# A change to a kernel

A Trainium2 kernel in Tile. Each change is traced through the code before it is run; then its result is given, and at the end why.

## The inputs

From the reference program:

~~~python
D_MODEL = 1024
BATCH = 1
SEQ = 256
DEPTH = 2
GRID_W = 64
CTX_LEN = 256
HEAD_DIM = 64
Q_BLOCK = 128
D_FF = 2816
N_MOD = 9
ROPE_BASE = 10000.0
EPS = 1e-6
NEG = -1e30
A_HEADS = 8
A_KV_HEADS = 2
A_WINDOW = 128
B_HEADS = 4
B_V_DIM = 2 * HEAD_DIM
C_HEADS = 8
C_Q_RANK = 768
C_KV_RANK = 256
C_NOPE = 64
C_ROPE = 32
C_V = 64
D_HEADS = 8
D_WIN_ROWS = 8
D_WIN_COLS = 16
N_EVEN = (DEPTH + 1) // 2
N_ODD = DEPTH // 2
AB_SPLITS = (A_HEADS * HEAD_DIM, B_HEADS * 2 * HEAD_DIM, A_KV_HEADS * HEAD_DIM, A_KV_HEADS * HEAD_DIM, B_HEADS * 2 * HEAD_DIM, B_HEADS * B_V_DIM)
AB_Q_WIDTH = AB_SPLITS[0] + AB_SPLITS[1]
AB_IN = sum(AB_SPLITS)
AB_OUT = A_HEADS * HEAD_DIM + B_HEADS * B_V_DIM
CD_SPLITS = (C_Q_RANK, D_HEADS * HEAD_DIM, C_KV_RANK + C_ROPE, D_HEADS * HEAD_DIM, D_HEADS * HEAD_DIM)
CD_Q_WIDTH = CD_SPLITS[0] + CD_SPLITS[1]
CD_IN = sum(CD_SPLITS)
CD_OUT = C_HEADS * C_V + D_HEADS * HEAD_DIM
kernel_name = "hybrid_dit_window_diff_mla_natten_macaron"
~~~

The reference program's inputs, by name, type and shape:

~~~text
x: float32 [1, 256, 1024]
c: float32 [1, 1024]
ctx: float32 [1, 256, 1024]
c_ctx: float32 [1024]
w_mod: float32 [2, 1024, 9216]
b_mod: float32 [2, 9216]
ffn1_w_gate: float32 [2, 1024, 2816]
ffn1_w_up: float32 [2, 1024, 2816]
ffn1_w_down: float32 [2, 2816, 1024]
ffn2_w_gate: float32 [2, 1024, 2816]
ffn2_w_up: float32 [2, 1024, 2816]
ffn2_w_down: float32 [2, 2816, 1024]
ab_w_in: float32 [1, 1024, 2304]
ab_w_out: float32 [1, 1024, 1024]
a_q_norm: float32 [1, 64]
a_k_norm: float32 [1, 64]
a_sink: float32 [1, 8]
b_q_norm: float32 [1, 64]
b_k_norm: float32 [1, 64]
b_lambda_q1: float32 [1, 64]
b_lambda_k1: float32 [1, 64]
b_lambda_q2: float32 [1, 64]
b_lambda_k2: float32 [1, 64]
b_sub_norm: float32 [1, 128]
cd_w_in: float32 [1, 1024, 2592]
cd_w_out: float32 [1, 1024, 1024]
c_q_a_norm: float32 [1, 768]
c_kv_a_norm: float32 [1, 256]
c_w_uq: float32 [1, 768, 768]
c_w_ukv: float32 [1, 256, 1024]
c_q_nope_norm: float32 [1, 64]
c_q_rope_norm: float32 [1, 32]
c_k_nope_norm: float32 [1, 64]
c_k_rope_norm: float32 [1, 32]
d_q_norm: float32 [1, 64]
d_k_norm: float32 [1, 64]
d_rpb: float32 [1, 8, 15, 31]
~~~

## The kernel

This version passes the check below. Parts that the changes do not touch are left out, as marked.

~~~python
import math
from contextlib import ExitStack
import concourse.bass as bass
import concourse.tile as tile
from concourse import mybir
from concourse._compat import with_exitstack
F32 = mybir.dt.float32
R32 = mybir.dt.float32r
I32 = mybir.dt.int32
AF = mybir.ActivationFunctionType
ALU = mybir.AluOpType
AX = mybir.AxisListType
PSUM = bass.MemoryType.PSUM
P = 128
D = 1024
KC = 8
SEQ = 256
NTOK = 512
NF = 22
HD = 64
EPS = 1e-6
NEG = -1e30
HALF = (slice(0, 256), slice(256, 512))
LAM_INIT = 0.8 - 0.6 * math.exp(-0.3 * 0)
SHARED = {"gqn": "gaq", "gqr": "gak", "gkn": "gbq", "gkr": "gbk", "rqrc": "raqc",
          "rqrs": "raqs", "rkrc": "rakc", "rkrs": "raks", "krope": "rbqc", "cos32": "rbqs", "sin32": "rbkc",
          "cmask": "wmask"}
@with_exitstack
def tile_hybrid_dit(ctx: ExitStack, tc: tile.TileContext, I, out, dbg=None):
    nc = tc.nc
    V, S, T, Q = nc.vector, nc.scalar, nc.tensor, nc.sync
    cst = ctx.enter_context(tc.tile_pool(name="cst", bufs=1))
    xp = ctx.enter_context(tc.tile_pool(name="xp", bufs=8))
    hp = ctx.enter_context(tc.tile_pool(name="hp", bufs=8))
    rawp = ctx.enter_context(tc.tile_pool(name="rawp", bufs=3))
    hsp = ctx.enter_context(tc.tile_pool(name="hsp", bufs=4))
    wk = ctx.enter_context(tc.tile_pool(name="wk", bufs=4))
    prp = ctx.enter_context(tc.tile_pool(name="prp", bufs=6))
    small = ctx.enter_context(tc.tile_pool(name="small", bufs=4))
    actp = ctx.enter_context(tc.tile_pool(name="actp", bufs=12))
    otp = ctx.enter_context(tc.tile_pool(name="otp", bufs=4))
    ptp = ctx.enter_context(tc.tile_pool(name="ptp", bufs=4))
    psp = ctx.enter_context(tc.tile_pool(name="psp", bufs=3, space=PSUM))
    MAIN = ("mps", "gps", "dps", "ops", "pak", "paq", "pbk", "pbv", "pbq", "pckv", "pcq", "puq", "pukv",
            "pdk", "pdq", "pdv")
    def bank(name):
        if name.rstrip("01") in MAIN:
            return psp.tile([P, 512], F32, tag="mm", name=name)
        return psp.tile([P, 512], F32, tag="at", name=name, bufs=5)
    def w2(name):
        return wk.tile([P, 512], F32, tag="w2", name=name)
    def big(name):
        return actp.tile([P, 2, 512], R32, tag="act", name=name)
    def sml(n, name):
        return small.tile([P, n], F32, tag=f"s{n}", name=name)
    def mul(out_, a, b):
        V.tensor_tensor(out=out_, in0=a, in1=b, op=ALU.mult)
    def add(out_, a, b):
        V.tensor_tensor(out=out_, in0=a, in1=b, op=ALU.add)
    def split(h, l, src):
        S.activation(h, src, AF.Copy)
        V.tensor_tensor(out=l, in0=src, in1=h.bitcast(F32), op=ALU.subtract)
    def mm(ps, a, b, start, stop):
        T.matmul(ps, a, b, start=start, stop=stop)
    def mm3(ps, ah, al, bh, bl, start, stop):
        mm(ps, ah, bh, start, False)
        mm(ps, ah, bl, False, False)
        mm(ps, al, bh, False, stop)
    def rsqrt(dst, src, n, inv):
        xe, hi = sml(n, "xe"), sml(n, "hi")
        t = sml(n, "nt")
        V.tensor_scalar(out=xe, in0=src, scalar1=inv, scalar2=EPS, op0=ALU.mult, op1=ALU.add)
        V.tensor_scalar(out=hi.bitcast(I32), in0=xe.bitcast(I32), scalar1=1, scalar2=None,
                        op0=ALU.logical_shift_right)
        V.tensor_scalar(out=dst.bitcast(I32), in0=hi.bitcast(I32), scalar1=-1.0,
                        scalar2=float(0x5F3759DF), op0=ALU.mult, op1=ALU.add)
        for _ in range(3):
            V.scalar_tensor_tensor(out=t, in0=dst, scalar=-0.5, in1=dst, op0=ALU.mult, op1=ALU.mult)
            mul(t, t, xe)
            V.scalar_tensor_tensor(out=dst, in0=t, scalar=1.5, in1=dst, op0=ALU.add, op1=ALU.mult)
    def load_exp_tables():
        tc.keep_in_program_order(S.preload_act_table_set("natural_log_exp_and_others"))
    def rsqrt_act(dst, src, n, inv):
        xe, t = sml(n, "xe"), sml(n, "nt")
        V.tensor_scalar(out=xe, in0=src, scalar1=inv, scalar2=EPS, op0=ALU.mult, op1=ALU.add)
        S.activation(t, xe, AF.Ln)
        S.activation(dst, t, AF.Exp, scale=-0.5)
        V.scalar_tensor_tensor(out=t, in0=dst, scalar=-0.5, in1=dst, op0=ALU.mult, op1=ALU.mult)
        mul(t, t, xe)
        V.scalar_tensor_tensor(out=dst, in0=t, scalar=1.5, in1=dst, op0=ALU.add, op1=ALU.mult)
    def const(name, shape, src=None, dt=F32):
        t = cst.tile(shape, dt, tag=SHARED.get(name, name), name=name)
        if src is not None:
            Q.dma_start(out=t, in_=src)
        return t
    def bcast(src, n):
        return bass.AP(tensor=src.tensor, offset=src.offset, ap=[[0, P], [1, n]])
    cvec = const("cvec", [16, P])
    Q.dma_start(out=cvec[0:8], in_=I["c"].rearrange("o (k p) -> (o k) p", p=P))
    Q.dma_start(out=cvec[8:16], in_=I["c_ctx"].rearrange("(k p) -> k p", p=P))
    ident = const("ident", [P, P], I["k_ident"])
    ones = const("ones", [P, P])
    V.memset(ones, 1.0)
    cT = const("cT", [P, KC, 32])
    V.memset(cT, 0.0)
    bmod = const("bmod", [P, 256])
    V.memset(bmod, 0.0)
    modT = const("modT", [P, 2, 2, 9, KC])
    S.activation(cvec, cvec, AF.Silu)
    cps = bank("cps")
    T.transpose(cps[:, :16], cvec, ident[:16, :16])
    for v in range(2):
        V.tensor_copy(cT[:, :, v], cps[:, 8 * v:8 * v + 8])
    def mods(l, m):
        b = bmod
        for v in range(2):
            Q.dma_start(out=b.rearrange("(c r) f -> r c f", r=32)[v],
                        in_=I["b_mod"][l, m * D:(m + 1) * D].rearrange("(c f) -> c f", c=4))
        ps = bank("mps")
        for k in range(KC):
            raw = rawp.tile([P, 1024], F32, tag="raw", name="mraw")
            Q.dma_start(out=raw, in_=I["w_mod"][l, k * P:(k + 1) * P, m * D:(m + 1) * D])
            for c in range(4):
                T.matmul(ps[32 * c:32 * c + 32, :256], cT[:, k, :], raw[:, 256 * c:256 * c + 256],
                         start=(k == 0), stop=(k == KC - 1), tile_position=(0, 32 * c))
        st = w2("mst")[:, :256]
        add(st, ps[:, :256], b)
        pt = bank("mpt")
        for s in range(2):
            T.transpose(pt[:, s * P:(s + 1) * P], st[:, s * P:(s + 1) * P], ident)
        pv = pt[:, :256].rearrange("p (s c r) -> p c s r", s=2, r=32)
        for v in range(2):
            dst = modT[:, l, v, m, :].rearrange("p (c s) -> p c s", s=2)
            if m in (1, 4, 7):
                V.tensor_scalar(out=dst, in0=pv[:, :, :, v], scalar1=1.0, scalar2=None, op0=ALU.add)
            elif m in (2, 8):
                V.tensor_scalar(out=dst, in0=pv[:, :, :, v], scalar1=0.5, scalar2=None, op0=ALU.mult)
            else:
                V.tensor_copy(dst, pv[:, :, :, v])
    def wblock(parts, n):
        raw = rawp.tile([P, 1024], F32, tag="raw", name="raw")
        for dst, src in parts(raw):
            Q.dma_start(out=dst, in_=src)
        hs = hsp.tile([P, 2, 1024], R32, tag="hs", name="hs")
        split(hs[:, 0, :n], hs[:, 1, :n], raw[:, :n])
        return hs
    def wcols(w, k0, nk, c0, nw):
        src = w[k0 * P:(k0 + nk) * P, c0:c0 + nw].rearrange("(k p) f -> p k f", p=P)
        hs = wblock(lambda raw: [(raw[:, :nk * nw].rearrange("p (k f) -> p k f", k=nk), src)], nk * nw)
        return hs.rearrange("p s n -> p s n")[:, :, :nk * nw].rearrange("p s (k f) -> p s k f", k=nk)
    xT = [xp.tile([P, NTOK], F32, tag="xT", name=f"xT{k}") for k in range(KC)]
    ssum = const("ssum", [P, NTOK])
    hT = [None] * KC
    def residual(l, m, dc, ps, cols, final, only_lat=False):
        for v in range(2):
            a = max(cols.start, HALF[v].start)
            e = min(cols.stop, HALF[v].stop)
            if a >= e:
                continue
            V.scalar_tensor_tensor(out=xT[dc][:, a:e], in0=ps[:, a:e], scalar=modT[:, l, v, m, dc:dc + 1],
                                   in1=xT[dc][:, a:e], op0=ALU.mult, op1=ALU.add)
        if final:
            if dc == 0:
                S.activation(ssum[:, cols], xT[dc][:, cols], AF.Square)
            else:
                sq = w2("sq")
                S.activation(sq[:, cols], xT[dc][:, cols], AF.Square)
                add(ssum[:, cols], ssum[:, cols], sq[:, cols])
    def norm_half(l, m, v, rs=None):
        if m in (0, 3, 6) and v == 0:
            for k in range(KC):
                hT[k] = hp.tile([P, 2, NTOK], R32, tag="hT", name="hT")
        if rs is None:
            st = bank("nst")
            for b in range(2):
                tb = slice(HALF[v].start + b * P, HALF[v].start + (b + 1) * P)
                mm(st[:, b:b + 1], ssum[:, tb], ones[:, 0:1], True, True)
            rs = sml(2, "rs")
            (rsqrt if m == 0 else rsqrt_act)(rs, st[:, 0:2], 2, 1.0 / D)
        bc = bank("nbc")
        for b in range(2):
            dg = small.tile([P, P], F32, tag="dg", name="dg", bufs=2)
            V.tensor_scalar(out=dg, in0=ident, scalar1=rs[:, b:b + 1], scalar2=None, op0=ALU.mult)
            mm(bc[:, b * P:(b + 1) * P], ones, dg, True, True)
        for k in range(KC):
            t = prp.tile([P, 256], F32, tag="pr", name="nrm")
            sh = modT[:, l, v, m, k:k + 1]
            V.scalar_tensor_tensor(out=t, in0=xT[k][:, HALF[v]], scalar=modT[:, l, v, m + 1, k:k + 1],
                                   in1=bc[:, :256], op0=ALU.mult, op1=ALU.mult)
            S.activation(hT[k][:, 0, HALF[v]], t, AF.Identity, bias=sh)
            V.scalar_tensor_tensor(out=hT[k][:, 1, HALF[v]], in0=t, scalar=sh,
                                   in1=hT[k][:, 0, HALF[v]].bitcast(F32), op0=ALU.add, op1=ALU.subtract)
    def ffn(l, wg, wu, wd, m_gate, halves, after, hooks=()):
        ntok = 256 * len(halves)
        hooks = dict(hooks)
        def pair(fp, halved):
            tl = {}
            for nm, w in (("g", wg), ("u", wu)):
                ps2 = [bank(f"{nm}ps{i}") for i in range(2)]
                blks = [wcols(w, 4 * b, 4, 256 * fp, 256) for b in range(2)]
                tl[nm] = (ps2, blks)
            rng = [HALF[v] for v in halves] if halved else [slice(0, ntok)]
            for sl in rng:
                for nm in "gu":
                    ps2, blks = tl[nm]
                    for b in range(2):
                        for i in range(2):
                            for k in range(4):
                                kk = 4 * b + k
                                mm3(ps2[i][:, sl], blks[b][:, 0, k, P * i:P * i + P], blks[b][:, 1, k, P * i:P * i + P],
                                    hT[kk][:, 0, sl], hT[kk][:, 1, sl], kk == 0, kk == KC - 1)
            res = []
            for i in range(2):
                sg, af = w2("sg"), w2("af")
                fi = (f0 + 2 * fp + i) % 8
                pl, tg = {6: (ptp, "pt"), 7: (otp, "ot")}.get(fi, (actp, "act"))
                ah = pl.tile([P, 2, 512], R32, tag=tg, name="ah")
                S.activation(sg[:, :ntok], tl["g"][0][i][:, :ntok], AF.Silu)
                mul(af[:, :ntok], sg[:, :ntok], tl["u"][0][i][:, :ntok])
                split(ah[:, 0, :ntok], ah[:, 1, :ntok], af[:, :ntok])
                res.append(ah)
            return res
        f0 = 0
        for part, npair in enumerate((6, 5)):
            acts = []
            for fp in range(npair):
                acts += pair(f0 // 2 + fp, part == 0 and fp == 0)
                for h in hooks.get(f0 // 2 + fp, ()):
                    h()
            nf = 2 * npair
            last = part == 1
            for dp in range(4):
                blks = [wcols(wd, f0 + b, min(4, nf - b), 256 * dp, 256) for b in range(0, nf, 4)]
                ps2 = [bank(f"dps{i}") for i in range(2)]
                rng = [HALF[v] for v in halves] if last and dp == 3 and len(halves) > 1 else [slice(0, ntok)]
                for sl in rng:
                    for b in range(0, nf, 4):
                        for i in range(2):
                            for f in range(min(4, nf - b)):
                                mm3(ps2[i][:, sl], blks[b // 4][:, 0, f, P * i:P * i + P],
                                    blks[b // 4][:, 1, f, P * i:P * i + P],
                                    acts[b + f][:, 0, sl], acts[b + f][:, 1, sl], b + f == 0, b + f == nf - 1)
                    for i in range(2):
                        residual(l, m_gate, 2 * dp + i, ps2[i], sl, last and after is not None)
                        if last and after is None:
                            emit_out(2 * dp + i)
                    if last and dp == 3 and after is not None:
                        for v in halves:
                            if HALF[v].start >= sl.start and HALF[v].stop <= sl.stop:
                                after(v)
            f0 += nf
    outs = {}
    def emit_out(dc):
        if dc % 4 == 0:
            outs["t"] = [wk.tile([P, 512], F32, tag="w2", name=f"ot{b}") for b in range(2)]
        for b in range(2):
            pt = bank("otp")
            T.transpose(pt[:, :P], xT[dc][:, b * P:(b + 1) * P], ident)
            o = outs["t"][b][:, (dc % 4) * P:(dc % 4 + 1) * P]
            if b:
                S.copy(o, pt[:, :P])
            else:
                V.tensor_copy(o, pt[:, :P])
            if dc % 2 == 1:
                c0 = (dc % 4 - 1) * P
                Q.dma_start(out=out[b * P:(b + 1) * P, (dc - 1) * P:(dc + 1) * P],
                            in_=outs["t"][b][:, c0:c0 + 256])
    mods(0, 1)
    mods(0, 0)
    ss0 = const("ss0", [P, 4])
    xin = []
    for tb in range(4):
        t = actp.tile([P, D], F32, tag="act", name=f"xin{tb}")
        src = I["x"][0] if tb < 2 else I["ctx"][0]
        Q.dma_start(out=t, in_=src[(tb % 2) * P:(tb % 2 + 1) * P, :])
        xin.append(t)
        sqt = actp.tile([P, D], F32, tag="act", name=f"xsq{tb}")
        S.activation(sqt, t, AF.Square, accum_out=ss0[:, tb:tb + 1])
    rs0 = const("rs0", [P, 4])
    rsqrt(rs0, ss0, 4, 1.0 / D)
    for k in range(KC):
        ps = bank("xps")
        for tb in range(4):
            T.transpose(ps[:, tb * P:(tb + 1) * P], xin[tb][:, k * P:(k + 1) * P], ident)
        V.tensor_copy(xT[k], ps)
    for v in range(2):
        norm_half(0, 0, v, rs0[:, 2 * v:2 * v + 2])
    def dump(name, ap):
        if dbg is not None and name in dbg:
            Q.dma_start(out=dbg[name], in_=ap)
    def gains(name, src, n, scale=None):
        t = const(name, [P, n], bcast(src, n))
        if scale is not None:
            V.tensor_scalar(out=t, in0=t, scalar1=scale, scalar2=None, op0=ALU.mult)
        return t
    def swapped(ap, nf):
        v = ap.rearrange("p (a h f) -> p a h f", h=2, f=nf)
        return v[:, :, ::-1, :]
    def rope_tables(name, g, n, cos, sin):
        nf = n // 4
        ct, st = const(name + "c", [P, 2, n]), const(name + "s", [P, 2, n])
        for tb in range(2):
            mul(ct[:, tb, :], cos[:, tb, :], g)
            mul(st[:, tb, :].rearrange("p (a h f) -> p a h f", h=2, f=nf),
                sin[:, tb, :].rearrange("p (a h f) -> p a h f", h=2, f=nf), swapped(g, nf))
        return ct, st
    def proj_tok(ps, blks, v, src, nk, per):
        for b in range(2):
            tb = slice(HALF[v].start + b * P, HALF[v].start + (b + 1) * P)
            for kk in range(nk):
                blk = blks[kk // per]
                mm3(ps[:, b, :], src[kk][:, 0, tb], src[kk][:, 1, tb],
                    blk[:, 0, kk % per, :], blk[:, 1, kk % per, :], kk == 0, kk == nk - 1)
# ... lines 314 to 341 left out
    def to_rows(parts, v, dst_of, idm, swap_of=None):
        nh = parts.shape[2]
        spf = []
        for b in range(2):
            sp = prp.tile([P, nh, 2, HD], R32, tag="pr", name="sp")
# ... lines 347 to 359 left out
    def values(ps, v, dst):
        n = ps.shape[2]
        for b in range(2):
            d = dst[:, 2 * v + b].rearrange("p s (r n) -> p s r n", n=n)
            src = ps[:, b].rearrange("p (o n) -> p o n", o=1).to_broadcast([P, P // n, n])
            split(d[:, 0], d[:, 1], src)
    def soft(scores, nctx, sink=None, mask=None):
        nb = 4 if nctx else 2
        nm, den, rd = sml(4, "nm"), sml(4, "den"), sml(4, "rd")
        for i in range(2):
# ... lines 370 to 392 left out
    def scale_rows(pr, rd):
        for i, p in enumerate(pr):
            if i < 2:
                V.tensor_scalar(out=p, in0=p, scalar1=rd[:, i:i + 1], scalar2=None, op0=ALU.mult)
            else:
                for b in range(2):
                    V.tensor_scalar(out=p[:, 256 * b:256 * b + 256], in0=p[:, 256 * b:256 * b + 256],
                                    scalar1=rd[:, 2 + b:3 + b], scalar2=None, op0=ALU.mult)
    def pp2(name):
        return prp.tile([P, 512], F32, tag="pr", name=name)
    def trans_probs(pr, nctx, idm):
        res = {}
        pt = bank("ptl")
# ... lines 406 to 408 left out
        t = ptp.tile([P, 2, 512], R32, tag="pt", name="ptl")
        split(t[:, 0], t[:, 1], pt)
        res["l"] = t
        if nctx:
            for c in range(2):
# ... lines 414 to 419 left out
                t = ptp.tile([P, 2, 512], R32, tag="pt", name="ptc")
                split(t[:, 0], t[:, 1], pt)
                res[c] = t
        else:
# ... lines 424 to 428 left out
            t = ptp.tile([P, 2, 512], R32, tag="pt", name="ptc")
            split(t[:, 0], t[:, 1], pt)
            res["c"] = t
        return res
    def out_proj(l, w_blocks, ots, halves, final, after=None):
        ntok = 256 * len(halves)
        for dp in range(4):
            blk = w_blocks(dp)
            ps2 = [bank(f"ops{i}") for i in range(2)]
            rng = [HALF[v] for v in halves] if final and dp == 3 and len(halves) > 1 else [slice(0, ntok)]
            for sl in rng:
                for i in range(2):
                    for j in range(4):
                        mm3(ps2[i][:, sl], blk[:, 0, j, P * i:P * i + P], blk[:, 1, j, P * i:P * i + P],
                            ots[j][:, 0, sl], ots[j][:, 1, sl], j == 0, j == 3)
                for i in range(2):
                    residual(l, 5, 2 * dp + i, ps2[i], sl, final)
                if final and dp == 3:
                    for v in halves:
                        if HALF[v].start >= sl.start and HALF[v].stop <= sl.stop:
                            after(v)
    def block4(hs):
        return hs.rearrange("p s (k f) -> p s k f", k=4)
    def mix0():
# ... lines 453 to 456 left out
        Q.dma_start(out=cos64, in_=I["k_cos64"].rearrange("(b p) e -> p b e", p=P))
        Q.dma_start(out=sin64, in_=I["k_sin64"].rearrange("(b p) e -> p b e", p=P))
# ... lines 459 to 478 left out
        def group(c0, nw=256):
            return [wcols(w_in, 4 * b, 4, c0, nw) for b in range(2)]
        def qk(src, v, nm, dst):
            g, rope = tabs[nm]
            head_norm(dst, src, src.shape[2], HD, g, rope if v == 0 else None)
        def heads(ps, nh):
            return ps.rearrange("p b (h e) -> p b h e", e=HD)
        kt = [big(f"akt{g}") for g in range(2)]
        va = [actp.tile([P, 4, 2, P], R32, tag="act", name=f"va{g}") for g in range(2)]
        blks = group(1024)
        for v in range(2):
            ps = bank("pak").rearrange("p (b n) -> p b n", b=2)
            proj_tok(ps, blks, v, hT, KC, 4)
            for g in range(2):
                values(ps[:, :, 128 + 64 * g:192 + 64 * g], v, va[g])
            tk = w2("tk")[:, :256].rearrange("p (b h e) -> p b h e", b=2, e=HD)
            qk(heads(ps[:, :, 0:128], 2), v, "ak", tk)
            to_rows(tk, v, lambda i, v=v: kt[2 * i][:, :, HALF[v]], ident, lambda i, v=v: kt[2 * i + 1][:, :, HALF[v]])
        qt = [big(f"aqt{j}") for j in range(4)]
        for g in range(2):
            blks = group(256 * g)
            for v in range(2):
                ps = bank("paq").rearrange("p (b n) -> p b n", b=2)
                proj_tok(ps, blks, v, hT, KC, 4)
                tk = w2("tk").rearrange("p (b h e) -> p b h e", b=2, e=HD)
                qk(heads(ps, 4), v, "aq", tk)
                to_rows(tk, v, lambda i, v=v, g=g: qt[2 * g + i][:, :, HALF[v]], ident)
        oa = []
        for j in range(4):
            o = otp.tile([P, 2, 512], R32, tag="ot", name="oa")
            oa.append(o)
            for x in range(2):
                hd, g = 2 * j + x, j // 2
                sc = [bank(f"asc{i}") for i in range(2)]
                for qb in range(2):
                    q = qt[j][:, x, qb * P:(qb + 1) * P]
                    mm(sc[qb], q, kt[0][:, g, :], True, False)
                    mm(sc[qb], q, kt[1][:, g, :], False, True)
                    add(sc[qb][:, (1 - qb) * P:(2 - qb) * P], sc[qb][:, (1 - qb) * P:(2 - qb) * P], wmask[:, qb, :])
                cc = bank("ascc")
                for qb in range(2):
                    q = qt[j][:, x, 256 + qb * P:256 + (qb + 1) * P]
                    mm(cc[:, 256 * qb:256 * qb + 256], q, kt[0][:, g, 256:512], True, False)
                    mm(cc[:, 256 * qb:256 * qb + 256], q, kt[1][:, g, 256:512], False, True)
                sc.append(cc)
                pr, rd = soft(sc, True, (sinkt[:, hd:hd + 1], nsink[:, hd:hd + 1]))
                scale_rows(pr, rd)
                pt = trans_probs(pr, True, ident)
                po = bank("apo")
                for c in range(2):
                    mm3(po, va[g][:, 2 + c, 0], va[g][:, 2 + c, 1], pt[c][:, 0], pt[c][:, 1], c == 0, False)
                for c in range(2):
                    sl = slice(256 * c, 256 * c + 256)
                    mm3(po[:, 0:256], va[g][:, c, 0], va[g][:, c, 1], pt["l"][:, 0, sl], pt["l"][:, 1, sl], False, c == 1)
                r = slice(64 * x, 64 * x + 64)
                split(o[r, 0], o[r, 1], po[r])
        def wa(dp):
            return wcols(w_out, 0, 4, 256 * dp, 256)
        ob = [None] * 4
        for hp2 in range(2):
            kt = [big(f"bkt{m}") for m in range(4)]
            vb = [actp.tile([P, 4, 2, P], R32, tag="act", name=f"vb{i}") for i in range(2)]
            qt = [big(f"bqt{m}") for m in range(2)]
            blks = group(1280 + 256 * hp2)
            for v in range(2):
                ps = bank("pbk").rearrange("p (b n) -> p b n", b=2)
                proj_tok(ps, blks, v, hT, KC, 4)
                tk = w2("tk").rearrange("p (b h e) -> p b h e", b=2, e=HD)
                qk(heads(ps, 4), v, "bk", tk)
                to_rows(tk, v, lambda i, v=v: kt[2 * i][:, :, HALF[v]], ident, lambda i, v=v: kt[2 * i + 1][:, :, HALF[v]])
            blks = group(1792 + 256 * hp2)
            for v in range(2):
                ps = bank("pbv").rearrange("p (b n) -> p b n", b=2)
                proj_tok(ps, blks, v, hT, KC, 4)
                for i in range(2):
                    values(ps[:, :, P * i:P * i + P], v, vb[i])
            blks = group(512 + 256 * hp2)
            for v in range(2):
                ps = bank("pbq").rearrange("p (b n) -> p b n", b=2)
                proj_tok(ps, blks, v, hT, KC, 4)
                tk = w2("tk").rearrange("p (b h e) -> p b h e", b=2, e=HD)
                qk(heads(ps, 4), v, "bq", tk)
                to_rows(tk, v, lambda i, v=v: qt[i][:, :, HALF[v]], ident)
            if hp2 == 0:
                out_proj(0, wa, oa, (0, 1), False)
            for i in range(2):
                prs = []
                for m in range(2):
# ... lines 567 to 579 left out
                    if m == 0:
                        scale_rows(pr, rd)
                        prs = pr
                    else:
                        V.tensor_scalar(out=rd, in0=rd, scalar1=nlam, scalar2=None, op0=ALU.mult)
                        for x, p in enumerate(pr):
                            for b in range(1 if x < 2 else 2):
                                c = slice(0, 512) if x < 2 else slice(256 * b, 256 * b + 256)
                                V.scalar_tensor_tensor(out=prs[x][:, c], in0=p[:, c], scalar=rd[:, x + b:x + b + 1],
                                                       in1=prs[x][:, c], op0=ALU.mult, op1=ALU.add)
                pt = trans_probs(prs, True, ident)
                y = w2("by").rearrange("p (b e) -> p b e", b=4)
                for v in range(2):
                    po = bank("bpo").rearrange("p (b n) -> p b n", b=2)
                    for qb in range(2):
                        n = 4 if v == 0 else 2
                        idx = 0
                        for c in range(2):
# ... lines 598 to 601 left out
                                idx += 1
                        if v == 0:
                            for c in range(2):
                                a = pt["l"][:, :, 256 * c + qb * P:256 * c + (qb + 1) * P]
                                for s in range(2):
                                    mm(po[:, qb, :], a[:, s, :], vb[i][:, c].rearrange("p s e -> p (s e)"),
                                       idx == 0, idx == 2 * n - 1)
                                    idx += 1
                    hv = w2("hv")[:, :256].rearrange("p (b e) -> p b e", b=2)
                    S.activation(hv, po[:, :, P:2 * P], AF.Copy)
                    add(y[:, 2 * v:2 * v + 2], po[:, :, 0:P], hv)
                sq = w2("bsq").rearrange("p (b e) -> p b e", b=4)
                S.activation(sq, y, AF.Square)
                ss, rs = sml(4, "bss"), sml(4, "brs")
                V.tensor_reduce(out=ss, in_=sq, axis=AX.X, op=ALU.add)
                rsqrt_act(rs, ss, 4, 1.0 / P)
                mul(y, y, rs.rearrange("p (b o) -> p b o", o=1).to_broadcast([P, 4, P]))
                po = bank("bot")
                for b in range(4):
                    T.transpose(po[:, b * P:(b + 1) * P], y[:, b, :], ident)
                o = otp.tile([P, 2, 512], R32, tag="ot", name="ob")
                S.activation(o[:, 0], po, AF.Copy, scale=gsub)
                V.scalar_tensor_tensor(out=o[:, 1], in0=po, scalar=gsub, in1=o[:, 0].bitcast(F32),
                                       op0=ALU.mult, op1=ALU.subtract)
                ob[2 * hp2 + i] = o
        def wb(dp):
            return wcols(w_out, 4, 4, 256 * dp, 256)
        out_proj(0, wb, ob, (0, 1), True, lambda v: norm_half(0, 6, v))
    def mix1():
        w_in, w_out = I["cd_w_in"][0], I["cd_w_out"][0]
        w_uq, w_ukv = I["c_w_uq"][0], I["c_w_ukv"][0]
        cos32 = const("cos32", [P, 2, 32], I["k_cos32"].rearrange("(b p) e -> p b e", p=P))
        sin32 = const("sin32", [P, 2, 32], I["k_sin32"].rearrange("(b p) e -> p b e", p=P))
        cmask = const("cmask", [P, 64], I["k_cmask"])
        qs = 96 ** -0.5
        gqn = gains("gqn", I["c_q_nope_norm"][0], 64, qs)
        gqr = gains("gqr", I["c_q_rope_norm"][0], 32, qs)
        mul(gqn, gqn, gains("gkn", I["c_k_nope_norm"][0], 64))
        gkr = gains("gkr", I["c_k_rope_norm"][0], 32)
        tqr = rope_tables("rqr", gqr, 32, cos32, sin32)
        tkr = rope_tables("rkr", gkr, 32, cos32, sin32)
        gdq = gains("gdq", I["d_q_norm"][0], HD, 0.125)
        mul(gdq, gdq, gains("gdk", I["d_k_norm"][0], HD))
        gqa = const("gqa", [P, 6], I["c_q_a_norm"][0].rearrange("(k p) -> p k", p=P))
        gkva = const("gkva", [P, 2], I["c_kv_a_norm"][0].rearrange("(k p) -> p k", p=P))
        def group(c0, nw=256):
            return [wcols(w_in, 4 * b, 4, c0, nw) for b in range(2)]
        def heads(ps, d=HD):
            return ps.rearrange("p b (h e) -> p b h e", e=d)
        def ranked(dst, ps, n, rs):
            for b in range(2):
                V.tensor_scalar(out=dst[:, b, :], in0=ps[:, b, :], scalar1=rs[:, b:b + 1], scalar2=None, op0=ALU.mult)
        ckv = [None, None]
        krope = const("krope", [P, 2, 2, 32])
        for v in range(2):
            ckv[v] = actp.tile([P, 2, 288], F32, tag="act", name="ckv")
        blks = [wcols(w_in, 0, 3, 1280, 288), wcols(w_in, 3, 3, 1280, 288), wcols(w_in, 6, 2, 1280, 288)]
        ckvT = [big("ckvT0"), big("ckvT1")]
        for v in range(2):
            for b in range(2):
                ps = bank("pckv")[:, :288].rearrange("p (b n) -> p b n", b=1)
                tb = slice(HALF[v].start + b * P, HALF[v].start + (b + 1) * P)
                for kk in range(KC):
                    mm3(ps[:, 0, :], hT[kk][:, 0, tb], hT[kk][:, 1, tb], blks[kk // 3][:, 0, kk % 3, :],
                        blks[kk // 3][:, 1, kk % 3, :], kk == 0, kk == KC - 1)
                S.copy(ckv[v][:, b, :], ps[:, 0, :])
            ss, rs = sml(2, "kss"), sml(2, "krs")
# ... lines 669 to 672 left out
            head_norm(krope[:, v].rearrange("p b (h e) -> p b h e", h=1), ckv[v][:, :, 256:288].rearrange("p b (h e) -> p b h e", h=1),
                      1, 32, gkr, tkr if v == 0 else None)
            ranked(ckv[v][:, :, 0:256], ckv[v][:, :, 0:256], 256, rs)
            pt = bank("kvt")
# ... lines 677 to 684 left out
        cq = [actp.tile([P, 2, 384], F32, tag="act", name=f"cq{i}") for i in range(2)]
        ssq = const("ssq", [P, 2, 3])
        for gI in range(3):
            blks = group(256 * gI)
            ps = bank("pcq").rearrange("p (b n) -> p b n", b=2)
            proj_tok(ps, blks, 0, hT, KC, 4)
            sq = w2("cqs").rearrange("p (b n) -> p b n", b=2)
            S.activation(sq, ps, AF.Square)
# ... lines 693 to 704 left out
            for x in range(2):
                k = 2 * i + x
                for b in range(2):
                    T.transpose(pt[:, 256 * x + b * P:256 * x + (b + 1) * P],
                                cq[k // 3][:, b, (k % 3) * P:(k % 3 + 1) * P], ident)
            for x in range(2):
                k = 2 * i + x
                src, dst = pt[:, 256 * x:256 * x + 256], cqT[i][:, :, 256 * x:256 * x + 256]
                S.activation(dst[:, 0], src, AF.Copy, scale=gqa[:, k:k + 1])
                V.scalar_tensor_tensor(out=dst[:, 1], in0=src, scalar=gqa[:, k:k + 1], in1=dst[:, 0].bitcast(F32),
                                       op0=ALU.mult, op1=ALU.subtract)
        cqs = [cqT[k // 2][:, :, 256 * (k % 2):256 * (k % 2) + 256] for k in range(6)]
        def mini_soft(sc):
            pr, rd = soft(sc, False)
            scale_rows(pr, rd)
            return pr
        def pv(vt, pt, r, o):
            po = bank("cpo")[:, :256]
            for c in range(2):
                sl = slice(256 * c, 256 * c + 256)
                mm3(po, vt[:, 2 + c, 0], vt[:, 2 + c, 1], pt["c"][:, 0, sl], pt["c"][:, 1, sl], c == 0, False)
            for c in range(2):
                sl = slice(256 * c, 256 * c + 256)
                mm3(po, vt[:, c, 0], vt[:, c, 1], pt["l"][:, 0, sl], pt["l"][:, 1, sl], False, c == 1)
            split(o[r, 0, 0:256], o[r, 1, 0:256], po[r])
        oc = []
        for hg in range(2):
            qt = [big(f"cqt{i}") for i in range(2)]
            blks = [wcols(w_uq, 2 * b, 2, 384 * hg, 384) for b in range(3)]
            tq = [w2(f"tq{b}")[:, :384] for b in range(2)]
            psb = []
            for b in range(2):
                ps = bank("puq")[:, :384]
                tb = slice(b * P, (b + 1) * P)
                for kk in range(6):
                    mm3(ps, cqs[kk][:, 0, tb], cqs[kk][:, 1, tb], blks[kk // 2][:, 0, kk % 2, :],
                        blks[kk // 2][:, 1, kk % 2, :], kk == 0, kk == 5)
                raw = w2("uqr")[:, :384]
                S.copy(raw, ps)
                psb.append(raw)
            for b in range(2):
                rv = psb[b].rearrange("p (h e) -> p h e", e=96)
                tv = tq[b].rearrange("p (h e) -> p h e", e=96)
                head_norm1(tv[:, :, 0:64], rv[:, :, 0:64], 4, 64, gqn, None, b)
                head_norm1(tv[:, :, 64:96], rv[:, :, 64:96], 4, 32, gqr, tqr, b)
            for h in range(4):
                pt = bank("cqtr")
                for b in range(2):
                    T.transpose(pt[:96, b * P:(b + 1) * P], tq[b][:, 96 * h:96 * h + 96], ident)
                c = slice(256 * (h % 2), 256 * (h % 2) + 256)
                split(qt[h // 2][:96, 0, c], qt[h // 2][:96, 1, c], pt[:96, :256])
            kt = [big(f"ckt{i}") for i in range(4)]
            vt = [actp.tile([P, 4, 2, P], R32, tag="act", name=f"cvt{i}") for i in range(2)]
# ... lines 758 to 777 left out
            for i in range(2):
                o = otp.tile([P, 2, 512], R32, tag="ot", name="oc")
# ... lines 780 to 789 left out
        def wc(dp):
            return wcols(w_out, 0, 4, 256 * dp, 256)
        od = []
        for hg in range(2):
            kt = [big(f"dkt{m}") for m in range(4)]
            qt = [big(f"dqt{m}") for m in range(2)]
            vt = [actp.tile([P, 4, 2, P], R32, tag="act", name=f"dvt{i}") for i in range(2)]
            blks = group(1568 + 256 * hg)
            for v in range(2):
                ps = bank("pdk").rearrange("p (b n) -> p b n", b=2)
                proj_tok(ps, blks, v, hT, KC, 4)
                tk = w2("tk").rearrange("p (b h e) -> p b h e", b=2, e=HD)
                head_norm(tk, heads(ps), 4, HD, None, None)
                to_rows(tk, v, lambda i, v=v: kt[2 * i][:, :, HALF[v]], ident, lambda i, v=v: kt[2 * i + 1][:, :, HALF[v]])
            blks = group(768 + 256 * hg)
            ps = bank("pdq").rearrange("p (b n) -> p b n", b=2)
            proj_tok(ps, blks, 0, hT, KC, 4)
            tk = w2("tk").rearrange("p (b h e) -> p b h e", b=2, e=HD)
            head_norm(tk, heads(ps), 4, HD, gdq, None)
            to_rows(tk, 0, lambda i: qt[i].rearrange("p s n -> p (s n)").rearrange("p (x n) -> p x n", x=4)[:, 0:2, :], perm)
            blks = group(2080 + 256 * hg)
            for v in range(2):
                ps = bank("pdv").rearrange("p (b n) -> p b n", b=2)
                proj_tok(ps, blks, v, hT, KC, 4)
                for i in range(2):
                    values(ps[:, :, P * i:P * i + P], v, vt[i])
            if hg == 0:
                out_proj(1, wc, oc, (0,), False)
            for i in range(2):
                o = otp.tile([P, 2, 512], R32, tag="ot", name="od")
                od.append(o)
                for x in range(2):
# ... lines 822 to 840 left out
                    pv(vt[i], pt, slice(64 * x, 64 * x + 64), o)
        def wd(dp):
            return wcols(w_out, 4, 4, 256 * dp, 256)
        out_proj(1, wd, od, (0,), True, lambda v: norm_half(1, 6, v))
    def head_norm1(dst, src, nh, d, gain, rope, b):
        sq = w2("hsq")[:, :nh * d].rearrange("p (h e) -> p h e", e=d)
# ... lines 847 to 852 left out
            return mul(dst, src, rb)
        t = w2("ht")[:, :nh * d].rearrange("p (h e) -> p h e", e=d)
        mul(t, src, rb)
        if rope is None:
            mul(dst, t, gain.rearrange("p (o e) -> p o e", o=1).to_broadcast([P, nh, d]))
            return
        ct, st = rope
        nf = d // 4
        u = w2("hu")[:, :nh * d].rearrange("p (h e) -> p h e", e=d)
        mul(u, t, ct[:, b, :].rearrange("p (o e) -> p o e", o=1).to_broadcast([P, nh, d]))
        for x in range(2):
            o = dst.rearrange("p h (a x f) -> p h a x f", x=2, f=nf)[:, :, :, x]
            i0 = t.rearrange("p h (a x f) -> p h a x f", x=2, f=nf)[:, :, :, 1 - x]
            i1 = st[:, b].rearrange("p (o a x f) -> p o a x f", o=1, x=2, f=nf)[:, :, :, x]
            mul(o, i0, i1.to_broadcast([P, nh, 2, nf]))
        add(dst, dst, u)
    wmask = const("wmask", [P, 2, P], I["k_wmask"].rearrange("b p k -> p b k"))
    perm = const("perm", [P, P], I["k_perm"])
    stop = 9 if dbg is None else dbg["stop"]
    def probe():
        if dbg is not None:
            for k in range(KC):
                Q.dma_start(out=dbg[f"x{k}"], in_=xT[k])
    def w(l, n):
        return [I[f"ffn{n}_w_{x}"][l] for x in ("gate", "up", "down")]
    ffn(0, *w(0, 1), 2, (0, 1), lambda v: (load_exp_tables() if v == 0 else None, norm_half(0, 3, v)),
        {0: [lambda: mods(0, 2)], 2: [lambda: mods(0, 4)], 4: [lambda: mods(0, 3)], 6: [lambda: mods(0, 5)]})
    if stop == 0:
        return probe()
    mods(0, 7)
    mods(0, 6)
    mix0()
    if stop == 1:
        return probe()
    ffn(0, *w(0, 2), 8, (0, 1), lambda v: norm_half(1, 0, v),
        {0: [lambda: mods(0, 8)], 2: [lambda: mods(1, 1)], 4: [lambda: mods(1, 0)], 6: [lambda: mods(1, 2)]})
    if stop == 2:
        return probe()
    ffn(1, *w(1, 1), 2, (0, 1), lambda v: (load_exp_tables() if v == 0 else None, norm_half(1, 3, v)),
        {2: [lambda: mods(1, 4)], 4: [lambda: mods(1, 3)], 6: [lambda: mods(1, 5)]})
    if stop == 3:
        return probe()
    mods(1, 7)
    mods(1, 6)
    mods(1, 8)
    mix1()
    if stop == 4:
        return probe()
    ffn(1, *w(1, 2), 8, (0,), None)
def consts():
    import numpy as np
    c = {"k_ident": np.eye(P, dtype=np.float32)}
    t = np.arange(SEQ)
    for n in (64, 32):
        nf = n // 4
        inv = np.float32(10000.0) ** (-np.arange(nf, dtype=np.float32) / np.float32(nf))
        row, col = (t // 64).astype(np.float32), (t % 64).astype(np.float32)
        ang = np.stack([row[:, None] * inv, col[:, None] * inv], 1).astype(np.float32)
        cs, sn = np.cos(ang), np.sin(ang)
        c[f"k_cos{n}"] = np.ascontiguousarray(np.stack([cs, cs], 2).reshape(SEQ, n).astype(np.float32))
        c[f"k_sin{n}"] = np.ascontiguousarray(np.stack([-sn, sn], 2).reshape(SEQ, n).astype(np.float32))
    q, k = np.arange(P)[:, None], np.arange(P)[None, :]
    m0 = np.where(np.abs(q - (k + P)) <= 128, 0.0, NEG)
    m1 = np.where(np.abs(q + P - k) <= 128, 0.0, NEG)
    c["k_wmask"] = np.stack([m0, m1]).astype(np.float32)
    qc, kc = 63 - (np.arange(P) % 64)[:, None], np.arange(64)[None, :]
    cs = np.clip(qc - 8, 0, 48)
    c["k_cmask"] = np.where((kc >= cs) & (kc < cs + 16), 0.0, NEG).astype(np.float32)
    pm = np.zeros((P, P), np.float32)
    pm[np.arange(P), (np.arange(P) // 64) * 64 + 63 - np.arange(P) % 64] = 1.0
    c["k_perm"] = pm
    return c
_OUT = (SEQ, D)
def kernel(**inputs):
# ... lines 927 to 931 left out
    for name, value in list(inputs.items()) + list(consts().items()):
        a = _np.ascontiguousarray(value)
        arrays[f"in_{name}_dram"] = a
        aps[name] = nc.dram_tensor(f"in_{name}_dram", a.shape, mybir.dt.from_np(a.dtype), kind="ExternalInput").ap()
    out = nc.dram_tensor("out_0_dram", _OUT, F32, kind="ExternalOutput").ap()
# ... lines 937 to 941 left out
~~~

## The check

Each version is built for the chip and then run in the instruction-level simulator with its race detector on. The run must end, and the outputs must be finite and agree with the reference within bounds. A version can fail by a data race, a semaphore race, a deadlock, NaN or inf, wrong values, a read of memory that it has not written, or a refusal by the build. The simulator fills memory that was never written with NaN and refuses most reads of bytes that still belong to an earlier tile. Tile gives a tile its slot at its first write; tiles of one tag take their slots in the order in which the code first writes them, while other ready work may be reordered; a deadlock over slots is found when the kernel is built.

## Change 1, to the kernel above

~~~diff
--- before.py
+++ after.py
@@ -111,18 +111,21 @@
     T.transpose(cps[:, :16], cvec, ident[:16, :16])
     for v in range(2):
         V.tensor_copy(cT[:, :, v], cps[:, 8 * v:8 * v + 8])
-    def mods(l, m):
+    def mod_steps(l, m):
         b = bmod
         for v in range(2):
             Q.dma_start(out=b.rearrange("(c r) f -> r c f", r=32)[v],
                         in_=I["b_mod"][l, m * D:(m + 1) * D].rearrange("(c f) -> c f", c=4))
         ps = bank("mps")
         for k in range(KC):
-            raw = rawp.tile([P, 1024], F32, tag="raw", name="mraw")
-            Q.dma_start(out=raw, in_=I["w_mod"][l, k * P:(k + 1) * P, m * D:(m + 1) * D])
-            for c in range(4):
-                T.matmul(ps[32 * c:32 * c + 32, :256], cT[:, k, :], raw[:, 256 * c:256 * c + 256],
-                         start=(k == 0), stop=(k == KC - 1), tile_position=(0, 32 * c))
+            for h in range(2):
+                raw = rawp.tile([P, 512], F32, tag="mraw", name="mraw")
+                Q.dma_start(out=raw, in_=I["w_mod"][l, k * P:(k + 1) * P, m * D + 512 * h:m * D + 512 * h + 512])
+                for c in (2 * h, 2 * h + 1):
+                    T.matmul(ps[32 * c:32 * c + 32, :256], cT[:, k, :], raw[:, 256 * (c % 2):256 * (c % 2) + 256],
+                             start=(k == 0), stop=(k == KC - 1), tile_position=(0, 32 * c))
+            if k < KC - 1:
+                yield
         st = w2("mst")[:, :256]
         add(st, ps[:, :256], b)
         pt = bank("mpt")
@@ -137,6 +140,17 @@
                 V.tensor_scalar(out=dst, in0=pv[:, :, :, v], scalar1=0.5, scalar2=None, op0=ALU.mult)
             else:
                 V.tensor_copy(dst, pv[:, :, :, v])
+        yield
+    mod_queue = []
+    def queue_mods(l, *ms):
+        mod_queue.extend(mod_steps(l, m) for m in ms)
+    def pump(n):
+        while n and mod_queue:
+            try:
+                next(mod_queue[0])
+                n -= 1
+            except StopIteration:
+                mod_queue.pop(0)
     def wblock(parts, n):
         raw = rawp.tile([P, 1024], F32, tag="raw", name="raw")
         for dst, src in parts(raw):
@@ -190,9 +204,8 @@
             S.activation(hT[k][:, 0, HALF[v]], t, AF.Identity, bias=sh)
             V.scalar_tensor_tensor(out=hT[k][:, 1, HALF[v]], in0=t, scalar=sh,
                                    in1=hT[k][:, 0, HALF[v]].bitcast(F32), op0=ALU.add, op1=ALU.subtract)
-    def ffn(l, wg, wu, wd, m_gate, halves, after, hooks=()):
+    def ffn(l, wg, wu, wd, m_gate, halves, after, steps=0):
         ntok = 256 * len(halves)
-        hooks = dict(hooks)
         def pair(fp, halved):
             tl = {}
             for nm, w in (("g", wg), ("u", wu)):
@@ -204,6 +217,7 @@
                 for nm in "gu":
                     ps2, blks = tl[nm]
                     for b in range(2):
+                        pump(steps)
                         for i in range(2):
                             for k in range(4):
                                 kk = 4 * b + k
@@ -225,8 +239,6 @@
             acts = []
             for fp in range(npair):
                 acts += pair(f0 // 2 + fp, part == 0 and fp == 0)
-                for h in hooks.get(f0 // 2 + fp, ()):
-                    h()
             nf = 2 * npair
             last = part == 1
             for dp in range(4):
@@ -265,8 +277,8 @@
                 c0 = (dc % 4 - 1) * P
                 Q.dma_start(out=out[b * P:(b + 1) * P, (dc - 1) * P:(dc + 1) * P],
                             in_=outs["t"][b][:, c0:c0 + 256])
-    mods(0, 1)
-    mods(0, 0)
+    queue_mods(0, 1, 0)
+    pump(99)
     ss0 = const("ss0", [P, 4])
     xin = []
     for tb in range(4):
@@ -532,6 +544,7 @@
                     mm3(po[:, 0:256], va[g][:, c, 0], va[g][:, c, 1], pt["l"][:, 0, sl], pt["l"][:, 1, sl], False, c == 1)
                 r = slice(64 * x, 64 * x + 64)
                 split(o[r, 0], o[r, 1], po[r])
+                pump(4)
         def wa(dp):
             return wcols(w_out, 0, 4, 256 * dp, 256)
         ob = [None] * 4
@@ -624,6 +637,7 @@
                 V.scalar_tensor_tensor(out=o[:, 1], in0=po, scalar=gsub, in1=o[:, 0].bitcast(F32),
                                        op0=ALU.mult, op1=ALU.subtract)
                 ob[2 * hp2 + i] = o
+                pump(12)
         def wb(dp):
             return wcols(w_out, 4, 4, 256 * dp, 256)
         out_proj(0, wb, ob, (0, 1), True, lambda v: norm_half(0, 6, v))
@@ -727,6 +741,7 @@
                 sl = slice(256 * c, 256 * c + 256)
                 mm3(po, vt[:, c, 0], vt[:, c, 1], pt["l"][:, 0, sl], pt["l"][:, 1, sl], False, c == 1)
             split(o[r, 0, 0:256], o[r, 1, 0:256], po[r])
+            pump(2)
         oc = []
         for hg in range(2):
             qt = [big(f"cqt{i}") for i in range(2)]
@@ -875,27 +890,25 @@
                 Q.dma_start(out=dbg[f"x{k}"], in_=xT[k])
     def w(l, n):
         return [I[f"ffn{n}_w_{x}"][l] for x in ("gate", "up", "down")]
-    ffn(0, *w(0, 1), 2, (0, 1), lambda v: (load_exp_tables() if v == 0 else None, norm_half(0, 3, v)),
-        {0: [lambda: mods(0, 2)], 2: [lambda: mods(0, 4)], 4: [lambda: mods(0, 3)], 6: [lambda: mods(0, 5)]})
+    queue_mods(0, 2, 4, 3)
+    ffn(0, *w(0, 1), 2, (0, 1), lambda v: (load_exp_tables() if v == 0 else None, norm_half(0, 3, v)), 1)
     if stop == 0:
         return probe()
-    mods(0, 7)
-    mods(0, 6)
+    queue_mods(0, 5, 7, 6, 8)
+    queue_mods(1, 1, 0, 2, 4, 3, 5)
     mix0()
+    pump(99)
     if stop == 1:
         return probe()
-    ffn(0, *w(0, 2), 8, (0, 1), lambda v: norm_half(1, 0, v),
-        {0: [lambda: mods(0, 8)], 2: [lambda: mods(1, 1)], 4: [lambda: mods(1, 0)], 6: [lambda: mods(1, 2)]})
+    ffn(0, *w(0, 2), 8, (0, 1), lambda v: norm_half(1, 0, v))
     if stop == 2:
         return probe()
-    ffn(1, *w(1, 1), 2, (0, 1), lambda v: (load_exp_tables() if v == 0 else None, norm_half(1, 3, v)),
-        {2: [lambda: mods(1, 4)], 4: [lambda: mods(1, 3)], 6: [lambda: mods(1, 5)]})
+    ffn(1, *w(1, 1), 2, (0, 1), lambda v: (load_exp_tables() if v == 0 else None, norm_half(1, 3, v)))
     if stop == 3:
         return probe()
-    mods(1, 7)
-    mods(1, 6)
-    mods(1, 8)
+    queue_mods(1, 7, 6, 8)
     mix1()
+    pump(99)
     if stop == 4:
         return probe()
     ffn(1, *w(1, 2), 8, (0,), None)
~~~

### Trace

1. The hunks, in order.
 - `mods` becomes the generator `mod_steps`. It still uses `bmod`, bank `mps` (tag "mm"), `w2("mst")` and `mpt` (tag "at"). The weight chunk `raw` changes from `[P, 1024]` under tag "raw" to `[P, 512]` under a new tag "mraw" in `rawp`.
 - `mod_queue`, `queue_mods` and `pump` are new Python helpers.
 - `ffn` loses `hooks`, gains `steps`, and calls `pump(steps)` before each `b` block.
 - The start becomes `queue_mods(0, 1, 0)` with `pump(99)`.
 - `pump(4)` goes after each A head, `pump(12)` after each B head, and `pump(2)` at the end of `pv`.
 - The calls at the bottom queue the other modulations.

2. Chunk indices. At h=0 the DMA takes columns m*D to m*D+511 and feeds c=0,1 from raw columns 0 and 256. At h=1 it takes m*D+512 to m*D+1023, and c=2,3 read raw columns 0 and 256 again. Old c=3 read column 768 of the full row, and 512+256=768. Rows 32*c of `ps` and `tile_position=(0, 32 * c)` are unchanged. The values match for k=0, 3 and 7.

3. Accumulation across yields. Does other PE work between steps disturb `ps`? The group has its bank until the `add`, and other tiles have other banks. Each column tile starts once, at k=0, in its own 32-partition quadrant. The Trainium skill's PSUM page states that clearing is per bank and quadrant, so the four groups are independent.

4. Step count and laziness. Yields occur after k=0 to 6 and once after the stores, giving 8 counted steps per modulation. `StopIteration` pops the generator without lowering n. Only `mod_queue[0]` advances, so `bmod` is reloaded only after the previous `add` has been issued, and Tile's dependency tracking orders the write after that read.

5. Are the modulations written before use?
 - Start: two modulations are 16 steps, and 99 suffices for `norm_half(0, 0, ...)`.
 - First ffn: three modulations are 24 steps. Pair 0 is halved, so it pumps 2*2*2=8; every later pair pumps 4. The 24 finish after pair 4, before the first `dps`, whose residual reads m=2. Entries 3 and 4 are read later still.
 - mix0: ten modulations are 80 steps. Eight A heads pump 32, finishing 5, 7, 6 and 8 of layer 0 before `out_proj` reads m=5. Four B heads pump 48, finishing all ten before the final `norm_half(0, 6, v)`.
 - mix1: 24 steps are needed. Part D visibly calls `pv` 2*2*2=8 times, 16 steps. The part C loop is partly left out, but each `oc` tile is filled 64 rows at a time as in D; four such tiles would mean 8 calls and 16 more steps. That count reaches 32 before `norm_half(1, 6, v)`.

6. Can the held "mm" bank deadlock? There are 3 slots. A pair holds `gps0` and `gps1`, and an open `mps` takes the third. When one modulation ends inside a pair, the next `mps` can take the bank that the old `add` frees, and that `add` needs one `w2` slot and no later matmul. `ups0`, `ups1` and `mpt` use 3 of the 5 "at" slots. In A and B, score and output banks are "at", leaving "mm" to `mps`; after 32 and 56 steps no modulation is open at the projections. No cycle appears.

7. Space: does the new tag cost anything? `wblock` still allocates `[P, 1024]` under "raw", so those 3 slots stay at 4096 bytes. The tag "mraw" inherits `bufs=3` and adds 3*2048 = 6144 bytes per partition. The change gives nothing back.

8. The large pools, in bytes per partition:
 - xp 8*2048 = 16384
 - hp 8*4096 = 32768
 - raw 3*4096 = 12288
 - hsp 4*8192 = 32768
 - wk 4*2048 = 8192
 - prp 6*2048 = 12288
 - actp 12*4096 = 49152
 - otp 4*4096 = 16384
 - ptp 4*4096 = 16384

 Their sum is 196608. The Trainium skill's SBUF page gives about 208 KiB usable on trn2 after the descriptor scratch, 212992 bytes. Before the change 16384 remain for `cst` and `small`; after it, 10240.

9. `cst` from printed lines:
 - cvec, ident, ones and perm: 4*512 = 2048
 - cT 1024, bmod 1024, modT 2*2*9*8*4 = 1152, ssum 2048, wmask 1024
 - ss0 and rs0: at least 32

 That is 8352. The shared slots, at only the sizes printed in `mix1`, add:
 - krope 512, cos32 and sin32 512
 - gqn, gqr, gkn and gkr 768
 - four rope tables of 256: 1024
 - gdq and gdk, which are not in the `SHARED` table, 512

 These are 3328 more, so `cst` is at least 11680. `small` adds dg 2*512 = 1024 and its narrow tags. At least 12704 bytes are needed against 10240.

10. Does the same sum fit the passing version? The left-out lines of `mix0` hide the true sizes of the shared slots. With 64-wide tables, four gains of 256 and eight tables of 512 make 5120, plus 512 for gdq and gdk: `cst` is about 13984. Tiny constants, dg and narrow tags bring the rest to roughly 15.8 KB, just inside 16384. How `cos64` and `sin64` are stored is not printed; they get explicit DMAs, unlike a `const` with a source. The estimate is consistent with a nearly full SBUF, and the `SHARED` table shows constants already reusing slots. The lower bound in step 9 does not depend on that estimate.

11. Weighing. The indices, the step counts of the visible loops and the bank order hold. The 6144 bytes of "mraw" put even the printed minimum, 196608+6144+12704 = 215456, above 212992 bytes, about 2.4 KB over. This is met before any simulation, and on every schedule. The remaining doubt is whether the builder's limit is larger than the stated usable figure. The forecast is that the build refuses the kernel for lack of SBUF space.

Verdict before the run: the build refuses it (chance of passing: 11 in 100).

### Result

The version was refused by the build.

~~~text
ValueError: Not enough space for pool "ptp" with 16 kb per partition, max_allocated=0 in MemoryType.SB. There was 10.53125 kb per partition left
  Pool allocated at kernel.py:42
  line 951, in kernel: tile_hybrid_dit(tc, aps, out)
~~~

## Trying a fix

Step 7 found it: tag "mraw" adds 3*2048 bytes, 6 kb. Pool "ptp" asks 16 kb and 10.53125 kb remain, 5.46875 kb short. One "mraw" buffer would still leave only 14.53125 kb, so the half chunks must reuse the "raw" slots, leaving 16.53125 kb.

~~~diff
--- before.py
+++ after.py
@@ -120,5 +120,5 @@
         for k in range(KC):
             for h in range(2):
-                raw = rawp.tile([P, 512], F32, tag="mraw", name="mraw")
+                raw = rawp.tile([P, 512], F32, tag="raw", name="mraw")
                 Q.dma_start(out=raw, in_=I["w_mod"][l, k * P:(k + 1) * P, m * D + 512 * h:m * D + 512 * h + 512])
                 for c in (2 * h, 2 * h + 1):
~~~

Without "mraw" the pool returns to its old size, and "ptp" fits with 0.53125 kb over. The new risk is order within "raw": half chunks now alternate with weight blocks over 3 slots. A chunk waits only for its "mm" bank, freed by an earlier add, and a weight block only for an "hs" slot, freed by earlier matmuls, so no cycle shows. The left-out part C loop and faults hidden by the refusal remain as doubts. Chance of passing: 85 in 100.

The patched version passed the check.

The pass confirms that the space total was the only fault the check found. The patch cures that fault; the patched version was not run on a chip. Given up: separate chunk slots, so chunks and weight blocks share three again. "must reuse" is too strong: `bufs=2` on `rawp` also totals 12288 bytes (not run). "waits only for its "mm" bank, freed by an earlier add" is false: "raw" slots count, and the Silu reads free `gps` banks. A weight block too waits for a "raw" slot, not "only for an "hs" slot".

## Why change 1 failed

The deciding rule is how Tile sizes a pool: each tag reserves its buffer count, the pool's unless the tag names its own, at that tag's largest tile, whether or not another tag there has idle slots. Before the change the modulation chunks and the weight blocks had one tag and one size, so the chunks cost no space of their own. The build refuses the version, so no program exists and nothing reaches a chip.

The trace in hindsight. The forecast was right, and steps 7 to 9 decided it. Their 2464-byte excess was a lower bound; the message shows 5600.

Step 10 guessed at the left-out `mix0` constants. With about 212,800 usable bytes, the message leaves about 15,700 for `cst` and `small`, which agrees with its "roughly 15.8 KB". Step 5's eight calls in part C also rested on left-out lines.

The result settles step 11's doubt about a larger builder limit: no such room existed. The failing version did not test bank order and step counts, since the build stopped first. The patched version keeps the same queue and pump calls, and it passed.

To carry over. When a change gives a tile its own tag in a pool whose old tag stays in use with its largest tile unchanged, add the buffer count times the new tile size to the per-partition total, and compare the sum with the usable space per partition. A smaller tile under a new tag can still cost space.
